# A change to a kernel

A Trainium2 kernel in Tile. Each change is traced through the code before it is run; then its result is given, and at the end why.

## The inputs

From the reference program:

~~~python
D_MODEL = 1024
BATCH = 1
SEQ = 2048
DEPTH = 2
DEC_BATCH = 8
DEC_SEQ = 1
PAST_LEN = 16384
PAGE_SIZE = 128
N_EVEN = (DEPTH + 1) // 2
N_ODD = DEPTH // 2
CONV_CH = D_MODEL // 2
CONV_K = 31
DN_HEAD_DIM = 128
DN_HEADS = (D_MODEL // 2) // DN_HEAD_DIM
DN_WIDTH = DN_HEADS * DN_HEAD_DIM
QKV_CH = 3 * DN_WIDTH
SC_K = 4
DN_CHUNK = 64
EVEN_IN = 3 * CONV_CH + QKV_CH + DN_WIDTH + 2 * DN_HEADS
EVEN_MIX = CONV_CH + DN_WIDTH
EVEN_SPLITS = (CONV_CH, 2 * CONV_CH, 3 * CONV_CH, 3 * CONV_CH + QKV_CH,
               3 * CONV_CH + QKV_CH + DN_WIDTH, 3 * CONV_CH + QKV_CH + DN_WIDTH + DN_HEADS)
POOL_WINDOWS = (2, 4, 8, 16)
POOL_WIDTH = D_MODEL
POOL_GROUP = POOL_WIDTH // len(POOL_WINDOWS)
POOL_BUF = max(POOL_WINDOWS) - 1
N_MEM = 256
XA_HEADS = 4
XA_HEAD_DIM = D_MODEL // XA_HEADS
XA_WIDTH = XA_HEADS * XA_HEAD_DIM
EPS = 1e-6
kernel_name = 'hybrid_conformer_deltanet_pool_decoder_step'
_first_inputs = setup_inputs
_narrow_inputs = setup_inputs
~~~

The reference program's inputs, by name, type and shape:

~~~text
x_prompt: float32 [1, 2048, 1024]
x_sample: float32 [8, 1, 1024]
state_conv_a: float32 [1, 8, 30, 512]
state_qkv_conv: float32 [1, 8, 3, 1536]
state_delta: float32 [1, 8, 4, 128, 128]
state_pool: float32 [1, 8, 15, 1024]
cache_mem_k: float32 [2, 8, 256, 4, 256]
cache_mem_v: float32 [2, 8, 256, 4, 256]
mem_prompt: float32 [1, 256, 1024]
norm_mix: float32 [2, 1024]
norm_xattn: float32 [2, 1024]
norm_final: float32 [1024]
w_in_even: float32 [1, 1024, 3592]
w_out_even: float32 [1, 1024, 1024]
dw_w: float32 [1, 31, 512]
dw_b: float32 [1, 512]
ln_a_g: float32 [1, 512]
ln_a_b: float32 [1, 512]
sc_w: float32 [1, 4, 1536]
a_log: float32 [1, 4]
dt_bias: float32 [1, 4]
dn_norm_g: float32 [1, 128]
w_in_odd: float32 [1, 1024, 2048]
w_pool: float32 [1, 4, 256, 256]
b_pool: float32 [1, 4, 256]
pool_scale: float32 [1, 1024]
w_out_odd: float32 [1, 1024, 1024]
w_xq: float32 [2, 1024, 1024]
w_xk: float32 [2, 1024, 1024]
w_xv: float32 [2, 1024, 1024]
w_xo: float32 [2, 1024, 1024]
~~~

## The kernel

This version passes the check below. Parts that the changes do not touch are left out, as marked.

~~~python
from contextlib import contextmanager
import numpy as np
import concourse.bass as bass
import concourse.tile as tile
from concourse import mybir
F32 = mybir.dt.float32
F32R = mybir.dt.float32r
I32 = mybir.dt.int32
AF = mybir.ActivationFunctionType
ALU = mybir.AluOpType
AX = mybir.AxisListType
PSUM = bass.MemoryType.PSUM
# ... lines 13 to 23 left out
class Pool:
    def __init__(self, F, p, bufs, base):
        self.F, self.p, self.bufs, self.hist, self.base = F, p, bufs, {}, base
        self.names = []
    def tile(self, shape, dtype, tag=None, name=None, bufs=None):
        kw = {}
        if tag is not None:
            kw["tag"] = tag
        if bufs is not None:
            kw["bufs"] = bufs
        h = self.hist.setdefault(tag or name, [])
        if len(h) >= (bufs or self.bufs):
            self.F.flush(h[0])
        t = self.p.tile(shape, dtype, name=name, **kw)
        self.names.append(t.tensor.name)
        self.F.slot[t.tensor.name] = self.base
        h.append(t.tensor.name)
        if len(h) > (bufs or self.bufs):
            self.F.slot[t.tensor.name] = self.F.last.get(h.pop(0), self.base)
        return t
class Flow:
# ... lines 45 to 82 left out
    def ready(self, ins, outs, eng):
# ... lines 84 to 86 left out
        for r in outs:
            n = r[0]
            if r[1] < 0:
                continue
# ... lines 91 to 93 left out
    def mark(self, ins, outs, eng, end, seen):
        for r in ins:
            lst = self.rd.setdefault(r[0], [])
            lst.append(r[1:] + (end, eng))
# ... lines 98 to 100 left out
        for r in outs:
# ... lines 102 to 104 left out
            lst.append(r[1:] + (seen, eng))
            self.last[r[0]] = max(self.last.get(r[0], 0.0), seen)
        self.cur = max(self.cur, seen)
    def _op(self, eng, cost, outs, ins, ins_=None):
# ... lines 109 to 139 left out
    def act_cost(in_, scale=1.0, bias=None, accum=None):
        return ((51.0 if in_.space == PSUM else 93.0) + (0.0 if isinstance(scale, float) else 93.0) +
                (0.0 if bias is None or isinstance(bias, float) else 93.0) + (0.0 if accum is None else 129.0))
    def act(self, out, in_, func, scale=1.0, bias=None, accum=None):
        self._op("act", fsz(out) / 1.2 + self.act_cost(in_, scale, bias, accum), [out, accum], [in_, scale, bias])
        kw = {}
        if bias is not None:
            kw["bias"] = bias
        if accum is not None:
            kw["accum_out"] = accum
        self.nc.scalar.activation(out=out, in_=in_, func=func, scale=scale, **kw)
    def copy(self, out, in_, scale=1.0):
        self.act(out, in_, AF.Copy, scale=scale)
    def move(self, out, in_, scale=None):
        n = fsz(out)
        if self.t["act"] + n / 1.2 + self.act_cost(in_, 1.0 if scale is None else scale) <= self.t["dve"] + n / 0.96 + 68:
            self.copy(out, in_, scale=1.0 if scale is None else scale)
        elif scale is None:
            self.vcopy(out, in_)
        else:
            self.ts(out, in_, scale, ALU.mult)
    def rows(self, out, in_, f):
        k, n = out.shape[1], out.shape[2]
        if self.t["act"] + k * (n / 1.2 + self.act_cost(in_, f)) <= self.t["dve"] + k * n / 0.96 + 68:
            for h in range(k):
                self.copy(out[:, h, :], in_[:, h, :], scale=f[:, h:h + 1])
# ... lines 166 to 171 left out
    def tt(self, out, a, b, op, eng="dve"):
        self._op(eng, fsz(out) / 0.96 + 68 if eng == "dve" else fsz(out) * 2.1 + 160, [out], [a, b])
        self._e(eng).tensor_tensor(out=out, in0=a, in1=b, op=op)
    def stt(self, out, a, s, b, op0, op1, accum=None, eng="dve", dep=0):
        c = 68 if isinstance(s, float) else 130
        self._op(eng, fsz(out) / 0.96 + c if eng == "dve" else fsz(out) * 2.1 + 160, [out, accum], [a, s, b])
        kw = {} if accum is None else {"accum_out": accum}
        self._e(eng).scalar_tensor_tensor(out=out, in0=a, scalar=s, in1=b, op0=op0, op1=op1, **kw)
# ... lines 180 to 187 left out
    def vcopy(self, out, in_, eng="dve"):
        self._op(eng, fsz(out) / 1.3 + 65, [out], [in_])
        self._e(eng).tensor_copy(out=out, in_=in_)
# ... lines 191 to 199 left out
    def memset(self, ap, v, eng="pool"):
# ... lines 201 to 211 left out
    def dma(self, out, in_, eng="sync"):
        load = in_.space == DRAM or out.space != DRAM
        here, there = (out, in_) if load else (in_, out)
        ni, no = here.tensor.name, there.tensor.name
        if self.pend:
            if load:
                self.flush(ni)
                self.flush(no)
            elif ni in self.pend and self.pend[ni][3]:
                self.flush(ni)
        t = self.ready([self.region(in_)], [self.region(out)], eng)
        if t > self.t["pe"]:
            names, t0, args, _ = self.pend.get(ni, (set(), 0.0, [], load))
            self.pend[ni] = names | {ni, no}, max(t, t0), args + [(out, in_, eng, t)], load
            if load:
                nb = 4
                for _, c in out.ap:
                    nb *= c
                self.cur = max(self.cur, max(t + 1125.0, self.ring) + nb / 360.0 + 900.0)
            else:
                self.cur = max(self.cur, t + 2000.0)
            return
        self._dma(out, in_, eng, t)
# ... lines 235 to 250 left out
        getattr(self.nc, eng).dma_start(out=out, in_=in_)
    def split(self, hi, lo, src, eng="dve", scale=1.0):
        self.copy(hi, src, scale=scale)
        self.tt(lo, src, hi.bitcast(F32), ALU.subtract, eng=eng)
    def spawn(self, gen, hi=1, front=False):
        item = [gen, 0.0, int(hi), None]
        i = 0
        while i < len(self.tasks) and (self.tasks[i][2] > item[2] or not front and self.tasks[i][2] == item[2]):
            i += 1
        self.tasks.insert(i, item)
# ... lines 261 to 271 left out
    def pump(self):
        moved = True
        while moved:
# ... lines 275 to 277 left out
            for item in self.tasks:
                if item[1] > self.t["pe"] or item[3] is not None and not item[3]():
                    continue
                if max(self.t["act"], self.t["dve"]) - self.t["pe"] > self.LIM[item[2]]:
                    continue
# ... lines 283 to 285 left out
    def until(self, cond):
        n = 0
        while not cond():
            self.t["pe"] += 100.0
            n += 1
            assert n < 100000, "nothing makes the condition true"
            yield
# ... lines 293 to 311 left out
class Res:
    def __init__(self, n):
        self.n = n
    def ok(self):
        return self.n > 0
    def take(self):
        assert self.n > 0
        self.n -= 1
    def give(self):
        self.n += 1
# ... lines 322 to 325 left out
def rsqrt(F, pool, y, x, n, tag, eng="dve"):
# ... lines 327 to 329 left out
    F.nc.vector.tensor_single_scalar(out=sh, in_=x.bitcast(I32), scalar=1, op=ALU.logical_shift_right)
    F.ts(y.bitcast(I32), sh, -1.0, ALU.mult, float(0x5F3759DF), ALU.add)
    for _ in range(3):
        F.tt(t, y, y, ALU.mult, eng=eng)
        F.stt(t, t, -0.5, x, ALU.mult, ALU.mult, eng=eng)
        F.stt(y, t, 1.5, y, ALU.add, ALU.mult, eng=eng)
def token_rstd(F, C, pool, ppool, acc, n, scale, tag):
    ncn = (n + 127) // 128
    ps = ppool.tile([128, 512], F32, tag="bg", name="ps_ss")
    for c in range(ncn):
        F.mm(ps[:, c * 64:(c + 1) * 64], acc[:, c * 128:(c + 1) * 128], C.ones[:, 0:64])
    x = pool.tile([128, ncn], F32, tag=tag + "x", name="ms")
    F.ts(x, ps[:, 0:ncn * 64].rearrange("p (c o) -> p c o", o=64)[:, :, 0], scale, ALU.mult, EPS, ALU.add)
# ... lines 343 to 345 left out
def spread(F, C, pool, ppool, r, n, tag, dg=None):
# ... lines 347 to 352 left out
    ps = ppool.tile([128, 512], F32, tag="bg", name="ps_bc")
# ... lines 354 to 368 left out
def split_steps(F, hi, lo, src):
    F.copy(hi, src)
# ... lines 371 to 373 left out
class Ring:
    def __init__(self, F, pool, n, raw, width=1024, lw=512, tag="r"):
        self.F, self.pool, self.n, self.nraw, self.width, self.lw, self.tag = F, pool, n, raw, width, lw, tag
        self.parts = width // lw
        self.src, self.first = [], {}
        self.tiles, self.raw, self.when, self.freed = {}, {}, {}, set()
# ... lines 380 to 383 left out
    def add(self, name, srcs, g=None, eng="sync"):
# ... lines 385 to 409 left out
        s, g, eng = self.src[self.nl // self.parts]
# ... lines 411 to 425 left out
    def loader(self):
        F, m = self.F, self.parts
        n = m * len(self.src)
        low = None
        for i in range(n):
# ... lines 431 to 445 left out
            if g is not None:
                q = 8 // m
                hk, rk = wk(hi, q), wk(r, q)
                for k in range(q):
                    F.copy(hk[:, k, :], rk[:, k, :], scale=g[:, q * h + k:q * h + k + 1])
# ... lines 451 to 455 left out
    def lower(self, b, h, hi, lo, r, g):
        def run():
            F = self.F
            if g is not None:
                q = 8 // self.parts
                hk, lk, rk = wk(hi, q), wk(lo, q), wk(r, q)
                for k in range(q):
                    F.stt(lk[:, k, :], rk[:, k, :], g[:, q * h + k:q * h + k + 1], hk[:, k, :].bitcast(F32), ALU.mult, ALU.subtract)
# ... lines 464 to 475 left out
def gates(F, C, cp, tp, bgp, D, st):
# ... lines 477 to 483 left out
    F.act(e, bl, AF.Exp, scale=-1.0)
# ... lines 485 to 491 left out
    F.act(e, e, AF.Exp, scale=-1.0)
# ... lines 493 to 498 left out
    F.stt(e, u, -1.0, e, ALU.add, ALU.subtract)
# ... lines 500 to 503 left out
    F.stt(x, x, 0.0, l, ALU.max, ALU.add)
# ... lines 505 to 507 left out
    pc = bgp.tile([128, 512], F32, tag="bg", name="ps_gc")
# ... lines 509 to 516 left out
    pt = bgp.tile([128, 512], F32, tag="bg", name="ps_gct")
    F.tr(pt[0:64, 0:128], st.gc, C.ident)
    gt = t("gct", (64, 128))
    F.copy(gt, pt[0:64, 0:128])
    F.dma(D.gc, gt)
    st.done.add("gates")
def phase1(F, C, I, D, st, P, R, mmp, bgp, loaders, mix, hp):
# ... lines 524 to 551 left out
    with F.tile_pool(name="x1", bufs=1, side="right") as xp:
        R.more = xp, NMORE, 33
        mh, ml = (x[:, :, 0:256] for x in ht[4])
        mdone, hfree = set(), Res(NX - 4)
        def memory():
            ms = []
            for q in range(4):
                m = xp.tile([128, 2, 256], F32, tag="x", name="mt", bufs=NX)
                F.dma(m, I["memT"][:, 2 * q:2 * q + 2, :])
                ms.append((m, F.cur))
# ... lines 562 to 565 left out
            for q, (m, t) in enumerate(ms):
# ... lines 567 to 569 left out
                F.copy(mh[:, c, :], m)
                yield
                F.tt(ml[:, c, :], m, mh[:, c, :].bitcast(F32), ALU.subtract)
                hfree.give()
            mdone.add(0)
        sums, xs, hdone = {}, {}, set()
        def loads():
            yield lambda: R.nl >= XSTART
            for t, (o, n) in enumerate(DT):
                for k in range(8):
                    yield hfree.ok
                    hfree.take()
# ... lines 582 to 586 left out
        def squares():
            for t, (o, n) in enumerate(DT):
                acc = xp.tile([128, ceil128(n)], F32, tag="acc", name="acc")
# ... lines 590 to 602 left out
                sums[t] = token_rstd(F, C, xp, bgp, acc, n, 1.0 / 1024, "n")
                yield
        def norms():
            for t, (o, n) in enumerate(DT):
                yield lambda: t in sums and (t < 4 or "kv" in sums)
                dg = xp.tile([128, 512], F32, tag="dg", name="dg", bufs=1)
                bc = yield from spread(F, C, xp, bgp, sums[t], n, "n", dg)
                for k in range(8):
                    x, _ = xs.pop((t, k))
                    F.stt(x, x, C.g_mix[:, 0, k:k + 1], bc[:, 0:n], ALU.mult, ALU.mult)
# ... lines 613 to 615 left out
                    F.copy(hs(t, 0, k), x)
                    yield
                    F.tt(hs(t, 1, k), x, hs(t, 0, k).bitcast(F32), ALU.subtract, eng=F.ve(n))
                    hfree.give()
# ... lines 620 to 627 left out
        def dense_start():
            yield from F.until(lambda: 0 in mdone)
            for b, (l, x, e) in enumerate(kvs):
                yield from F.until(lambda: R.has("kv", b))
# ... lines 632 to 637 left out
                F.copy(z[:, 0:256], ps[:, 0:256])
# ... lines 639 to 644 left out
            for t in range(5):
                yield from F.until(lambda: t in hdone)
                if t == 0:
                    F.copy(wbh[:, :, 0:8], wb)
                    F.tt(wbh[:, :, 8:16], wb, wbh[:, :, 0:8].bitcast(F32), ALU.subtract)
                for j in range(2):
                    yield from F.until(lambda: R.has("w", j))
                    yield from group(R.get("w", j), t, "z", j)
                yield from ba(t, wbh)
            R.free("w", 0)
            R.free("w", 1)
            yield from F.until(lambda: len(bdone) == 4)
        def ba(t, w):
            o, n = DT[t]
            ps = mmp.tile([128, 512], F32, tag="mm", name="ps_mm")
            for k in range(8):
                F.mm(ps[0:16, 0:n], w[:, k, :], hs(t, 0, k), start=(k == 0), stop=False)
            yield
            for k in range(8):
                F.mm(ps[0:8, 0:n], w[:, k, 0:8], hs(t, 1, k), start=False, stop=(k == 7))
            yield from F.until(lambda: len(bdone) >= min(t, 3))
            if t < 4:
                pas[0] = xp.tile([16, 520], F32, tag="pa", name="pa", bufs=1)
            c = 260 if t == 4 else 0
            F.copy(pas[0][:, c:c + n], ps[0:16, 0:n])
            if t != 3:
                F.spawn(ba2(min(t, 3), pas[0]), 2)
        def ba2(u, pa):
            yield
            ps = bgp.tile([128, 512], F32, tag="bg", name="ps_ba")
            for c in range(4):
                F.mm(ps[:, c * 64:(c + 1) * 64], pa[:, c * 128:c * 128 + 128], C.sel16)
            if u == 3:
                F.mm(ps[0:8, 256:320], pa[:, 512:520], C.sel16)
            yield
            F.copy(st.ba[:, 4 * u:4 * u + 4, :], ps[:, 0:256].rearrange("p (c o) -> p c o", o=64)[:, :, 0:8])
            if u == 3:
                F.copy(st.ba[0:8, 16, :], ps[0:8, 256:264])
            bdone.add(u)
        bdone, pas = set(), {}
        F.spawn(memory(), 2, front=True)
        F.spawn(loaders, 2, front=True)
        F.spawn(loads(), 1)
        F.spawn(squares(), 1)
        F.spawn(norms(), 1)
        for e in F.t:
            F.t[e] += 10000.0
        F.run(dense_start())
# ... lines 693 to 699 stand in the diff
        m = min(n, SEQ - o)
        if t == 0:
            gl[b] = ap.tile([128, 30 + SEQ], F32, tag="glu", name="glu", bufs=2)
            F.memset(gl[b][:, 0:30], 0.0)
        F.act(gl[b][:, 30 + o:30 + o + m], ps[:, 0:m], AF.Tanh, scale=0.5)
        if m < n:
            F.copy(st.ps[:, 4 + b, :], ps[:, m:n])
    def fin_val(b, t, n, ps):
        o = DT[t][0]
        m = min(n, SEQ - o)
        g = gl[b]
# ... lines 711 to 737 stand in the diff
        z = sop.tile([128, 512], F32, tag="so", name="so", bufs=2)
        F.act(z[:, 0:n], ps[:, 0:n], AF.Silu)
        F.dma(D.sg[b][:, o:o + n], z[:, 0:n])
    def fin_qkv(b, t, n, ps):
        o = DT[t][0]
        m = min(n, SEQ - o)
        if t < 4:
            rfree.take()
            r = bp.tile([128, 515], F32, tag="raw", name="raw", bufs=3)
            if t == 0:
                F.memset(r[:, 0:3], 0.0)
            else:
                F.vcopy(r[:, 0:3], rawt[b, t - 1][:, 512:515])
            rawt[b, t] = r
        q = 3 if t < 4 else 263
        r = rawt[b, min(t, 3)]
        F.copy(r[:, q:q + m], ps[:, 0:m])
        if m < n:
            F.copy(st.pq[:, b, :], ps[:, m:n])
            F.dma(D.o_qkv_p[b], r[:, 512:515])
        if t != 3:
            F.spawn(conv4(b, min(t, 3)), front=True)
    def conv4(b, t):
        yield qfree.ok
        qfree.take()
        r = rawt[b, t]
        acc = bp.tile([128, 512], F32, tag="qacc", name="qacc", bufs=2)
        F.copy(acc, r[:, 0:512], scale=C.scw[:, b, 0:1])
        for i in range(1, 4):
            F.stt(acc, r[:, i:i + 512], C.scw[:, b, i:i + 1], acc, ALU.mult, ALU.add)
        rfree.give()
        yield
        z = sop.tile([128, 512], F32, tag="so", name="so", bufs=2)
        F.act(z, acc, AF.Silu)
        F.dma(D.qkv[b][:, t * 512:(t + 1) * 512], z)
        qfree.give()
        qdone.add((b, t))
    fin = {"z": fin_z, "gate": fin_gate, "val": fin_val, "sg": fin_sg, "qkv": fin_qkv}
    def dense_main():
        i = 2
# ... lines 778 to 784 stand in the diff
                    yield from group(R.get("w", i + j), t, kind, b)
                    if t == 4:
                        R.free("w", i + j)
                if m is main[-1]:
                    if t:
                        P.close(f"h{t}")
                    st.done.add(f"h{t}")
            i += n
            if (kind, b) == ("z", 3):
                st.done.add("z")
    def tail():
# ... lines 796 to 802 stand in the diff
    F.spawn(tail(), 2)
    F.run(dense_main())
    P.close("so")
    st.done.add("so")
class Pools:
    def __init__(self, F):
        self.F, self.open = F, {}
    def __call__(self, name, bufs, **kw):
        self.open[name] = c = self.F.tile_pool(name=name, bufs=bufs, **kw)
        return c.__enter__()
    def close(self, *names):
        for n in names:
            self.open.pop(n).__exit__(None, None, None)
class Fill:
    def __init__(self, F, P, prev, mmp, I, D, C):
        self.F, self.P, self.mmp, self.D, self.C, self.wp = F, P, mmp, D, C, None
        self.units = [(l, hd, w) for l in range(2) for hd in range(4) for w in range(2)]
        R = self.R = Ring(F, prev.pool, 3, prev.nraw, 1024, 512, prev.tag)
        R.prev = prev
        self.RK = Ring(F, None, 2, 1, 512, 512, "k")
        for l, hd, which in self.units:
            e = slice(2 * hd, 2 * hd + 2)
            self.RK.add((l, hd, which), [(D.mv if which else D.mk)[l][2 * hd:2 * hd + 2]])
            R.add((l, hd, which), [I["w_xo" if which else "w_xqT"][l, e][:, :, 512 * f:512 * f + 512] for f in range(2)])
    def begin(self):
        self.wp = self.P("w2", 2, side="right")
        RK = self.RK
        RK.pool = RK.where[0][0] = self.wp
        yield from RK.loader()
    def run(self):
        F, R, D, C, mmp = self.F, self.R, self.D, self.C, self.mmp
        yield from F.until(lambda: self.wp is not None)
        RK, wp = self.RK, self.wp
        for i, u in enumerate(self.units):
            l, hd, which = u
            yield from F.until(lambda: RK.has(u, 0))
            kh, kl = (x.rearrange("p (e m) -> p e m", e=2) for x in RK.get(u, 0))
            for f in range(2):
                yield from F.until(lambda: R.has(u, f))
                w = R.get(u, f)
                for d2 in range(2):
                    g = wp.tile([128, 512], F32, tag="gv", name="gv", bufs=2)
                    ps = mmp.tile([128, 512], F32, tag="mm", name="ps_mm")
                    yield from F.until(lambda: F.slot.get(ps.tensor.name, 0.0) <= F.t["pe"] + 300.0)
                    if which == 0:
# ... lines 848 to 856 left out
                        for j in range(2):
                            db = 2 * d2 + j
                            c = slice(256 * j, 256 * j + 256)
                            F.move(g[:, c], ps[:, c], scale=C.g_x[:, l, 4 * f + db:4 * f + db + 1])
# ... lines 861 to 875 left out
def phase2(F, C, I, D, st, P, fill, hp, mmp, bgp, after):
    cq = sq = dx = lp = None
    left = {}
    def ps4():
        return bgp.tile([128, 4, 128], F32, tag="bg", name="ps_bg")
    def ps8():
        return bgp.tile([128, 8, 64], F32, tag="bg", name="ps_bg")
# ... lines 883 to 894 left out
    slots, vfree = Res(SL), Res(3)
    nxt = [0]
    done = {"A": set(), "T": set(), "L": set(), "S": {-1}, "N": set(), "P": set(), "U": set()}
# ... lines 898 to 906 left out
    def prep(n):
        yield lambda: nxt[0] == n and cq and (n < 4 or dx) and slots.n >= 2 - n % 2 and (n < SL or n // 2 - (SL+1)//2 in done["T"])
        nxt[0] += 1
        slots.take()
# ... lines 911 to 913 left out
        X.A = X.A2[:, n % 2]
# ... lines 915 to 933 left out
        for h in range(4):
            F.act(dec[:, h, :], dec[:, h, :], AF.Exp, bias=gate["gc"][:, h, n:n + 1])
# ... lines 936 to 939 left out
        F.stt(br[:, 8:12], br[:, 4:8], -1.0, gate["egc"][:, :, n], ALU.mult, ALU.mult)
# ... lines 941 to 950 left out
        for h in range(4):
            F.stt(X.A[:, h, :], pa[:, h, :], br[:, 4 + h:5 + h], dec[:, h, :], ALU.mult, ALU.mult)
        yield vfree.ok
        vfree.take()
# ... lines 955 to 962 left out
        F.stt(a16, ad[:, :, 16:32], m16[:, 1:2], a16, ALU.mult, ALU.add)
# ... lines 964 to 969 left out
        F.cur = t
# ... lines 971 to 974 left out
        done["A"].add(n)
# ... lines 976 to 988 left out
        vfree.give()
        done["P"].add(n)
    def inv16(t):
        yield lambda: inext[0] == t and done["A"] >= {2 * t, 2 * t + 1} and (t < 1 + NI or t - 1 - NI in done["U"])
# ... lines 993 to 997 left out
        F.select(out=x, in_=x, pattern=[[1, 16], [-1, 16]], compare_op=ALU.not_equal, fill=1.0, base=0, channel_multiplier=0)
# ... lines 999 to 1010 left out
        done["T"].add(t)
    def levels(t):
        yield lambda: lp and t in done["T"]
        U = A = hu[2 * t].A2.rearrange("p c h j -> p (c h) j")
# ... lines 1015 to 1019 left out
        done["U"].add(t)
# ... lines 1021 to 1029 left out
        F.move(b0, ps[:, :, 0:16], scale=m16[:, 0:1])
# ... lines 1031 to 1060 left out
        for o in (0, 64):
            F.move(U[o:o + 32, :, o + 32:o + 64], ps[o:o + 32, :, 0:32], scale=-1.0)
        yield b3free.ok
        b3free.take()
# ... lines 1065 to 1077 left out
        b3free.give()
        F.move(U[0:64, :, 64:128], ps[0:64], scale=-1.0)
        yield
        done["L"] |= {2 * t, 2 * t + 1}
    b3free, oq, ofree = Res(1), {}, Res(3)
# ... lines 1083 to 1086 left out
    def scan():
        yield lambda: sq
        S = [sq.tile([128, 128], F32, name=f"S{h}") for h in range(4)]
# ... lines 1090 to 1092 left out
        for n in range(16):
            yield lambda: n in done["L"]
# ... lines 1095 to 1099 left out
            for h in range(4):
                F.stt(x[:, h, :], pk[:, h, :], X.br[:, 8 + h:9 + h], X.bv[:, h, :], ALU.mult, ALU.add)
# ... lines 1102 to 1110 left out
            F.copy(vn, pv)
            yield ofree.ok
            ofree.take()
# ... lines 1114 to 1116 left out
            for h in range(4):
                F.stt(S[h], S[h], gate["gl"][:, h, n:n + 1], pd[:, h, :], ALU.mult, ALU.add)
# ... lines 1119 to 1122 left out
            if n + 2 < 16:
                qn.append(load_q(n + 2))
# ... lines 1125 to 1127 left out
            done["S"].add(n)
            slots.give()
# ... lines 1130 to 1132 left out
    def onorms(i):
        for n in range(i, 16, 2):
# ... lines 1135 to 1145 left out
            F.stt(os, os, 1.0 / 128, ss[:, 0:4], ALU.mult, ALU.add)
# ... lines 1147 to 1154 left out
            F.stt(z, pt, C.dng[:, 0:1], z, ALU.mult, ALU.mult)
            F.dma(D.b[n // 2].rearrange("h p t -> p h t")[:, :, 128 * (n % 2):128 * (n % 2) + 128], z)
            ofree.give()
            done["N"].add(n)
# ... lines 1159 to 1163 left out
    F.spawn(scan(), 2)
    for i in range(NL):
        F.spawn(every(levels, i, NL, 8), 2)
    for i in range(NI):
        F.spawn(every(inv16, i, NI, 8), 2)
    for i in range(2):
        F.spawn(onorms(i), 1)
    for i in range(NP):
        F.spawn(every(prep, i, NP), 2)
    def places():
        nonlocal cq, sq, dx, lp
        yield lambda: st.done >= {"h1", "tail"}
        cq = P("d2", 1, side="right")
        yield lambda: "h2" in st.done
        sq = P("s2", 1, side="right")
        F.spawn(fill.begin(), 2, front=True)
        yield lambda: "h3" in st.done
        lp = P("l2", 1, side="right")
        yield lambda: st.done >= {"h4", "so"}
        dx = P("d3", 1, side="right")
        yield lambda: len(done["P"]) == 16 and len(done["U"]) == 8
        P.close("h0")
        after.begin(mmp, bgp, done["N"])
        after.R.where[1][0] = P("ring", 1)
        yield lambda: len(done["L"]) == 16 and 13 in done["S"] and "fill" in st.done
        P.close("d3", "l2", "w2")
        after.W.p2 = P("work2", 1)
    def late():
        P.close("bg2", "mm2", "s2", "d2", "const1")
    def run():
        F.LIM = (1500.0, 3800.0, 1000000000.0)
        F.run(fill.run())
        st.done.add("fill")
        F.run(F.until(lambda: after.W is not None and after.W.p2 is not None))
        F.LIM = (2000.0, 6000.0, 1e9)
        after.go(lambda: len(done["N"]) == 16, late)
    F.spawn(places(), 2)
# ... lines 1201 to 1204 left out
def load_cols(F, dst, src, g, eng="sync"):
# ... lines 1206 to 1210 left out
class Work:
    def __init__(self, F, p, mmp, bgp):
        self.F, self.p, self.mmp, self.bgp = F, p, mmp, bgp
        self.p2 = self.sp = self.tpp = None
        self.xbuf, self.mbuf, self.sq = Res(1), Res(1), Res(1)
    def pair(self, w, n):
        return tuple(self.p2.tile([128, 8, n], F32R, tag=w + s, name=w + s, bufs=1) for s in "hl")
    def t(self, tag, shape, bufs=1):
# ... lines 1219 to 1221 left out
def square_sum(F, W, x, n, acc=None, last=True, eng="pool"):
    new = acc is None
    if new:
        acc = W.t("sqb", [128, 2, n])
# ... lines 1226 to 1241 left out
def tok_rstd(F, C, W, acc, n, scale):
    return token_rstd(F, C, W.p, W.bgp, acc, n, scale, "w")
def tok_spread(F, C, W, r, n):
    return spread(F, C, W.p, W.bgp, r, n, "w", dg=W.t("sqq", [128, ceil128(n)]))
def mm3(F, R, W, name, j, x, n):
    yield from F.until(lambda: R.has(name, j))
# ... lines 1248 to 1253 left out
def e2(F, C, W, I, D, st, R, bdone, over, grow, spawn):
# ... lines 1255 to 1257 left out
    ln, used = {}, set()
    def norm():
        for g in range(NG):
# ... lines 1261 to 1268 left out
            ps = W.bgp.tile([128, 512], F32, tag="bg", name="ps_mean")
            F.mm(ps[:, 0:n], C.ones, cs)
            F.stt(c, ps[:, 0:n].unsqueeze(1).to_broadcast([128, 4, n]), -1.0 / 512, c, ALU.mult, ALU.add)
# ... lines 1272 to 1279 left out
            for q in range(4):
                F.act(c[:, q, :], c[:, q, :], AF.Silu, scale=C.lng[:, q:q + 1], bias=C.lnb[:, q:q + 1])
            ln[g] = c
    def prep():
        for g in range(NG):
# ... lines 1285 to 1296 left out
            yield lambda: W.p2 is not None and res.ok()
            res.take()
# ... lines 1299 to 1308 left out
    def dense():
        xr = {(0, h): load_x(0, h) for h in range(2)}
        grown = False
        def wait(cond):
            nonlocal grown
            yield from F.until(lambda: cond() or not grown and over())
            if not grown and over():
                grow()
                grown = True
                yield from F.until(cond)
        for g in range(NG):
# ... lines 1320 to 1322 left out
            for j in range(8):
                yield from wait(lambda: R.has("wo_e", j))
                ps = yield from mm3(F, R, W, "wo_e", j, m, n)
                if j == 7:
                    res.give()
# ... lines 1328 to 1330 left out
                if q == 3:
                    F.dma(D.x1[g][:, 4 * h:4 * h + 4, :], x)
                    if g == 0:
                        F.copy(st.xs[:, 4 * h:4 * h + 4, :], x[:, :, 256:264])
# ... lines 1335 to 1339 left out
            st.done.add(("x", 0, g))
            if g == 0:
                yield from wait(lambda: grown)
                spawn()
    F.spawn(norm(), 1)
    return prep(), dense()
def attn(F, C, W, D, st, R, l, xin, xout):
    fin = xout is None
    gname, vname = f"G{l}", f"VW{l}"
    tfree = Res(1)
    ready, PT, tdone, ydone, ys, Ps = {}, {}, [], set(), {}, {}
    def prep():
        for g in range(NG):
            acc, ch = None, []
            yield lambda: ("x", l, g) in st.done
            for h in range(2):
# ... lines 1356 to 1358 left out
                if h == 0:
                    res = W.xbuf if g == 0 else W.mbuf
                    yield res.ok
                    res.take()
                    xs = W.pair("x" if g == 0 else "m", 256)
                    yield W.sq.ok
                    W.sq.take()
# ... lines 1366 to 1369 left out
            W.sq.give()
# ... lines 1371 to 1373 left out
    def softmax(i, hf, sc, r16):
# ... lines 1375 to 1382 left out
        P = Ps[i]
        for h in range(2):
            F.act(P[:, 2 * hf + h, :], sc[:, h, :], AF.Exp, scale=r16, bias=nb[:, h:h + 1], accum=sm[:, h:h + 1])
# ... lines 1386 to 1389 left out
        yield lambda: i // 2 in PT and tfree.ok()
        tfree.take()
# ... lines 1392 to 1399 left out
        F.copy(ph[:, q, t], ps)
        yield
        F.tt(pl[:, q, t], ps, ph[:, q, t].bitcast(F32), ALU.subtract)
        tdone.append(i)
# ... lines 1404 to 1406 left out
        tfree.give()
    def dense_s(g):
        yield from F.until(lambda: g in ready)
        (xh, xl), r16 = ready.pop(g)
        for i in (2 * g, 2 * g + 1):
            t = slice(128 * (i % 2), 128 * (i % 2) + 128)
            for hf in range(2):
# ... lines 1414 to 1416 left out
                for a, b in ((xh, 0), (xl, 0), (xh, 1)):
                    for k in range(8):
                        if i == 0:
                            yield from F.until(lambda: R.has(gname, k))
# ... lines 1421 to 1424 left out
                F.spawn(softmax(i, hf, sc.rearrange("p (h m) -> p h m", h=2), r16[:, i % 2:i % 2 + 1]), 2)
            if i % 2:
                (W.xbuf if g == 0 else W.mbuf).give()
# ... lines 1428 to 1434 left out
    def load_y(g):
        y = []
        for h in range(2):
            t = W.t(ytags(g)[h], [128, 4, 256])
            F.dma(t, xin[g][:, 4 * h:4 * h + 4, 0:256])
            y.append(t)
        return y
    def dense_pv(g):
        if fin and 0 < g < NG - 1:
            yield from F.until(lambda: g - 1 in ydone)
        yield from F.until(lambda: len(tdone) == 4 * g + 4)
        y = ys.pop(g) if g in ys else load_y(g)
        p = PT[g]
        for j in range(8):
            yield from F.until(lambda: R.has(vname, j))
# ... lines 1450 to 1453 left out
            if j == 7:
                (W.xbuf if g < NG - 1 else W.mbuf).give()
# ... lines 1456 to 1462 left out
        st.done.add(("x", "o", g))
        if fin:
            F.spawn(final(g, y), 1)
        elif g + 1 < NG:
            ys[g + 1] = load_y(g + 1)
    def final(g, y):
        yield W.sq.ok
        W.sq.take()
        acc = None
# ... lines 1472 to 1477 left out
        W.sq.give()
        for j in range(8):
            h, q = j // 4, j % 4
            F.stt(y[h][:, q, :], y[h][:, q, :], C.g_fin[:, j:j + 1], ps[:, 0:256], ALU.mult, ALU.mult)
# ... lines 1482 to 1486 left out
    def new_pt(g):
        res = W.xbuf if g < NG - 1 else W.mbuf
        yield from F.until(res.ok)
        res.take()
# ... lines 1491 to 1503 left out
def odd_u(F, C, W, I, D, st, R, rr):
    ready, rdone = {}, {}
    S = NSP()
    S.udone = S.pdone = S.zdone = -1
    def prep():
        for g in range(NG):
            n = gn(g)
            yield lambda: ("x", "o", g) in st.done and (g > 0 or "s0" in st.done)
            res = W.xbuf if g % 2 == 0 else W.mbuf
            acc = None
            for h in range(2):
# ... lines 1515 to 1518 left out
                if h == 0:
                    yield res.ok
                    res.take()
# ... lines 1522 to 1553 left out
    def pools():
        for v in range(4 * NG):
# ... lines 1556 to 1572 left out
            F.stt(z32[:, :, 0:256], z32[:, :, 0:256], 1.0 / w, u[:, :, 15:271], ALU.mult, ALU.subtract)
            if g == 0:
                q = slice(2 * gi, 2 * gi + 2)
                F.tt(S.ss[:, q], S.ss[:, q], S.us[:, q], ALU.add)
                F.stt(z32[:, :, 256:264], S.ss[:, q], 1.0 / w, S.us[:, q], ALU.mult, ALU.subtract)
            yield
            F.copy(S.zh[:, v % 2, :, 0:n], z32)
# ... lines 1580 to 1583 left out
    def dense_z(v):
        yield from F.until(lambda: S.pdone >= v)
# ... lines 1586 to 1588 left out
        yield from F.until(lambda: R.has("wp", 1))
        for j in range(2):
# ... lines 1591 to 1600 left out
            F.act(z[:, j, :], ps[:, 0:n], AF.Identity, scale=C.psc[:, q:q + 1], bias=C.pbs[:, q:q + 1])
# ... lines 1602 to 1605 left out
    def dense():
        yield from F.until(lambda: 0 in ready)
        setup()
        F.spawn(pools(), 2)
        for v in range(4 * NG):
            g, gi = v // 4, v % 4
            n = gn(g)
            if gi == 0:
                yield from F.until(lambda: g in ready)
                xs, res = ready.pop(g)
            yield from F.until(lambda: S.pdone >= v - 2)
            u = S.u[:, v % 2]
            F.copy(u[:, :, 0:15], S.halo[:, 2 * gi:2 * gi + 2, :])
            for j in range(2):
                q = 2 * gi + j
                ps = yield from mm3(F, R, W, "wu", q, xs, n)
                if q == 7:
                    res.give()
                yield from F.until(lambda: g in rdone)
# ... lines 1625 to 1630 left out
            F.copy(S.halo[:, 2 * gi:2 * gi + 2, :], u[:, :, 256:271])
# ... lines 1632 to 1634 left out
    def end():
# ... lines 1636 to 1641 left out
        st.done.add("ou")
    return prep(), dense(), end
def odd_g(F, C, W, D, st, R, rr, before, spawn):
    ready = {}
    def prep():
        for g in range(NG):
            n = gn(g)
            for h in range(2):
                x = W.t("f", [128, 4, n])
                F.dma(x, D.x2[g][:, 4 * h:4 * h + 4])
                if h == 0:
                    yield W.xbuf.ok
                    W.xbuf.take()
# ... lines 1655 to 1663 left out
    def dense():
        yield from F.until(lambda: 0 in ready)
        xs, rb = ready.pop(0)
        first = []
        for j in range(2):
            ps = yield from mm3(F, R, W, "wg", j, xs, gn(0))
            first.append(ps)
# ... lines 1671 to 1684 left out
        mdone = set()
        def gate(g, j, ps, rb, m, n):
# ... lines 1687 to 1697 left out
            F.copy(m[0][:, j, :], s)
# ... lines 1699 to 1703 left out
        for g in range(NG):
            n = gn(g)
            if g:
                yield from F.until(lambda: g in ready)
                xs, rb = ready.pop(g)
            for j in range(8):
# ... lines 1710 to 1713 left out
                if j == 0:
                    yield from F.until(W.mbuf.ok)
                    W.mbuf.take()
                    m = W.pair("m", n)
                if j == 7:
                    W.xbuf.give()
                yield from F.until(lambda: 8 * g + j < 2 or 8 * g + j - 2 in mdone)
                F.spawn(gate(g, j, ps, rb, m, n), 2)
# ... lines 1722 to 1724 left out
            for js in ((0, 1, 2), (3,), (4,), (5,), (6,), (7,)):
                o, st_ = (late, 6) if len(js) > 1 else (order, 8)
                pss = {j: W.ps() for j in js}
                for a in range(0, 24, st_):
                    for j in js:
                        yield from F.until(lambda: R.has("wo_o", j))
                        w = [wk(t) for t in R.get("wo_o", j)]
                        for i, (x, y, k) in enumerate(o[a:a + st_]):
                            if j < 3:
                                yield from F.until(lambda: 8 * g + k in mdone)
                            F.mm(pss[j][:, 0:n], w[x][:, k, :], m[y][:, k, :], start=(a + i == 0), stop=(a + i == 23))
                        yield
                for j in js:
                    h, q = j // 4, j % 4
                    x = xr[g, h]
                    if j == 7:
                        W.mbuf.give()
# ... lines 1742 to 1744 left out
                    if q == 3:
                        F.dma(D.x3[g][:, 4 * h:4 * h + 4, :], x)
                        if g == 0:
                            F.copy(st.xs[:, 4 * h:4 * h + 4, :], x[:, :, 256:264])
# ... lines 1749 to 1751 left out
            st.done.add(("x", 1, g))
            if g == 0:
                spawn()
# ... lines 1755 to 1759 left out
def colsum(F, C, bgp, x, n):
    ps = bgp.tile([128, 512], F32, tag="bg", name="ps_cs")
    F.mm(ps[:, 0:n], C.ones, x)
    return ps[:, 0:n]
def sample_mix(F, C, p, bgp, I, D, st):
    def t(shape, name):
        return p.tile(shape, F32, name="m_" + name, bufs=1)
    def sig(out, x, name):
        F.act(out, x, AF.Exp, scale=-1.0)
        F.ts(out, out, 1.0, ALU.add)
        F.recip(out, out)
    def t2(shape, tag, bufs=1):
# ... lines 1772 to 1780 left out
    def load(i):
        S = t2([128, 512], "S", 3)
# ... lines 1783 to 1788 left out
        nxt.append((cs, F.cur))
# ... lines 1790 to 1792 left out
    for b in range(4):
        cs, F.cur = nxt.pop(0)
# ... lines 1795 to 1798 left out
        F.tt(tp, cs, C.dww[:, b].unsqueeze(1).to_broadcast([128, 8, 31]), ALU.mult)
        F.red(c[:, b, :], tp, ALU.add)
        load(b + 2)
    F.stt(c, c, 2.0, C.dwb.unsqueeze(2).to_broadcast([128, 4, 8]), ALU.mult, ALU.add)
# ... lines 1803 to 1805 left out
        qs, F.cur = nxt.pop(0)
# ... lines 1807 to 1822 left out
    ps = colsum(F, C, bgp, sq, 64)
# ... lines 1824 to 1829 left out
    F.stt(kq[:, 1, :], s64[:, 0:32], 128 ** -0.5, r[:, 0:32], ALU.mult, ALU.mult)
# ... lines 1831 to 1837 left out
    ps = bgp.tile([128, 512], F32, tag="bg", name="ps_be")
    F.mm(ps[:, 0:64], C.ones[0:8, :], dg.rearrange("p a b c -> p (a b c)"))
    be = t([128, 2, 32], "be")
# ... lines 1841 to 1845 left out
    ps = colsum(F, C, bgp, kd, 32)
    F.vcopy(kd, ps)
    o = t([128, 32], "o")
    Sq, free, ready = {}, Res(3), []
    def loads():
        for e in range(8):
            yield free.ok
            free.take()
            S = t2([128, 512], "S", 3).rearrange("p (a b) -> p a b", a=4)
# ... lines 1855 to 1858 left out
    def steps(i):
        for e in range(i, 8, 2):
# ... lines 1861 to 1867 left out
            ps = bgp.tile([128, 512], F32, tag="bg", name="ps_ks")
# ... lines 1869 to 1878 left out
            ready.append(e)
            yield
            ps = bgp.tile([128, 512], F32, tag="bg", name="ps_vb")
            F.mm(ps, C.ones, dd.rearrange("p a b -> p (a b)"))
            for j in range(4):
                F.stt(S[:, j, :], ps[:, 128 * j:128 * j + 128], kq[:, 0, 4 * e + j:4 * e + j + 1], S[:, j, :], ALU.mult, ALU.add)
# ... lines 1885 to 1887 left out
            free.give()
    F.spawn(loads(), 2)
    F.spawn(steps(0), 2)
    F.spawn(steps(1), 2)
    yield lambda: len(ready) == 8
    zs = t([128, 4, 8], "zs")
    yield lambda: "z" in st.done
# ... lines 1895 to 1897 left out
    ps = colsum(F, C, bgp, kd, 32)
# ... lines 1899 to 1901 left out
    F.stt(o, o, C.dng[:, 0:1], zs.rearrange("p a b -> p (a b)"), ALU.mult, ALU.mult)
    F.dma(D.b[0].rearrange("h p t -> p h t")[:, :, 256:264], o.rearrange("p (a b) -> p a b", a=4))
    yield lambda: free.n == 3
    st.done.add("mix")
def sample_attn(F, C, W, I, D, st, l):
    E = "gpsimd"
    p, bgp = W.sp, W.bgp
    def t(shape, name, bufs=1):
# ... lines 1910 to 1917 left out
    ps = colsum(F, C, bgp, s8, 8)
# ... lines 1919 to 1925 left out
    def rows(x, w, hi):
# ... lines 1927 to 1930 left out
        def load(i):
            if i < 16:
                b = big()
                F.dma(b, w[i % 8][:, 512 * (i // 8):512 * (i // 8) + 512], eng=E)
                nxt.append((b, F.cur))
                F.now()
        load(0)
        for hf in range(2):
            acc = t([16, 512], "acc")
            for k in range(8):
# ... lines 1941 to 1950 left out
                ps = bgp.tile([128, 512], F32, tag="bg", name="ps_row")
# ... lines 1952 to 1961 left out
    if l:
        yield W.sq.ok
        W.sq.take()
    for x in rows(hs, I["w_xq_n"][l], place("sqb" if l else "rb")):
        if x is None:
            yield
            continue
        hf, acc = x
# ... lines 1970 to 1976 left out
    if l:
        W.sq.give()
    yield
    sc = t([128, 2, 32], "sc")
    for tok in range(8):
        for hf in range(2):
# ... lines 1983 to 1985 left out
            for mb in range(2):
# ... lines 1987 to 1989 left out
                for h in range(2):
                    j = kt_[:, 256 * h:256 * h + 256]
                    col = 4 * tok + 2 * hf + h
                    F.stt(j, kt_[:, 256 * h:256 * h + 256], 1.0, qb[:, 256 * h:256 * h + 256], ALU.mult, ALU.mult,
                          accum=sc[:, mb, col:col + 1])
    yield
    ps = bgp.tile([128, 512], F32, tag="bg", name="ps_sct")
# ... lines 1997 to 2001 left out
    P = t([32, 512], "acc")[:, 0:256]
    sm = t([32, 1], "sm")
    F.act(P, ps[0:32, 0:256], AF.Exp, scale=1.0 / 16, bias=mx, accum=sm)
    F.recip(sm, sm)
    F.ts(P, P, sm, ALU.mult)
    F.dma(D.sp[l], P, eng=E)
    yield
    oT = t([128, 8, 8], "oT")
    for tok in range(8):
        for hf in range(2):
            pb = big()
            F.dma(pb, D.sp[l][4 * tok + 2 * hf:4 * tok + 2 * hf + 2, :].rearrange("h m -> (h m)").unsqueeze(0).to_broadcast([128, 512]), eng=E)
            for db in range(2):
# ... lines 2015 to 2017 left out
                for h in range(2):
                    j = vt[:, 256 * h:256 * h + 256]
                    e = 2 * (2 * hf + h) + db
                    F.stt(j, vt[:, 256 * h:256 * h + 256], 1.0, pb[:, 256 * h:256 * h + 256], ALU.mult, ALU.mult,
                          accum=oT[:, e, tok:tok + 1])
    yield
    if l:
        yield lambda: ("x", 1, 7) in st.done
    for x in rows(oT, I["w_xo"][l], place("rb")):
        if x is None:
            yield
            continue
        hf, acc = x
        yield
        ps = bgp.tile([128, 512], F32, tag="bg", name="ps_ot")
# ... lines 2033 to 2038 left out
    if l == 0:
        F.dma(D.x2[0][:, :, 256:264], st.xs, eng=E)
        st.done.add("s0")
# ... lines 2042 to 2045 left out
    ps = colsum(F, C, bgp, s8, 8)
# ... lines 2047 to 2050 left out
    F.dma(D.o_y_s, hs, eng=E)
    st.done.add("s1")
class NS_:
    pass
def consts(F, tc, I, cp, p1):
    nc = F.nc
    C = NS_()
    C.ones = cp.tile([128, 128], F32, name="ones")
    F.memset(C.ones, 1.0)
    z = p1.tile([128, 128], F32, name="zeros")
    C.zeros = z
    F.memset(z, 0.0)
    C.ident = cp.tile([128, 128], F32, name="ident")
    F.select(out=C.ident, in_=z, pattern=[[-1, 128]], compare_op=ALU.not_equal, fill=1.0, base=0, channel_multiplier=1)
    C.sel16 = p1.tile([16, 64], F32, name="sel16")
    F.select(out=C.sel16, in_=z[0:16, 0:64], pattern=[[-1, 64]], compare_op=ALU.not_equal, fill=1.0, base=0, channel_multiplier=1)
    F.select(out=C.sel16, in_=C.sel16, pattern=[[-1, 64]], compare_op=ALU.not_equal, fill=1.0, base=-8, channel_multiplier=1)
# ... lines 2068 to 2071 left out
    C.g_mix = vec("g_mix", [128, 2, 8], I["norm_mix"], cp)
    C.dww = vec("dww", [128, 4, 31], I["dw_w"])
    C.dwb = vec("dwb", [128, 4], I["dw_b"])
    C.scw = vec("scw", [128, 12, 4], I["sc_w"])
    F.ts(C.dww, C.dww, 0.5, ALU.mult)
    C.tri = p1.tile([128, 128], F32, name="tri")
    dn = p1.tile([128, 3], F32, name="dn")
    C.dng, C.m16 = dn[:, 0:1], dn[:, 1:3]
    F.dma(C.dng, I["dn_g"])
    e8 = C.tri[:, 0:8]
    F.select(out=e8, in_=C.ones[:, 0:8], pattern=[[-16, 8]], compare_op=ALU.is_ge, fill=0.0, base=0, channel_multiplier=1)
    F.select(out=e8, in_=e8, pattern=[[16, 8]], compare_op=ALU.is_ge, fill=0.0, base=15, channel_multiplier=-1)
    F.red(C.m16, e8.rearrange("p (b s) -> p s b", s=2), ALU.add)
    F.select(out=C.tri, in_=C.ones, pattern=[[1, 128]], compare_op=ALU.is_ge, fill=0.0, base=0, channel_multiplier=-1)
    C.negm = C.zeros
    F.select(out=C.negm, in_=C.zeros, pattern=[[-1, 128]], compare_op=ALU.is_ge, fill=-1e30, base=0, channel_multiplier=1)
    C.dtb = vec("dtb", [128, 4], I["dt_bias"].to_broadcast([128, 4]))
    C.alog = vec("alog", [128, 4], I["a_log"].to_broadcast([128, 4]))
# ... lines 2090 to 2095 left out
    C.g_x = vec("g_x", [128, 2, 8], I["norm_xattn"])
    C.lng = vec("lng", [128, 4], I["ln_a_g"])
    C.lnb = vec("lnb", [128, 4], I["ln_a_b"])
    C.psc = vec("psc", [128, 8], I["pool_scale"])
    C.pbs = vec("pbs", [128, 8], I["b_pool"])
    F.tt(C.pbs, C.pbs, C.psc, ALU.mult)
    C.g_fin = vec("g_fin", [128, 8], I["norm_final"])
NR = 1
class Rest:
    def __init__(self, F, C, P, I, D, st):
        self.F, self.C, self.P, self.I, self.D, self.st, self.W = F, C, P, I, D, st, None
    def ring(self, prev):
        C, D, I = self.C, self.D, self.I
# ... lines 2109 to 2120 left out
    def begin(self, mmp, bgp, bdone):
        F, C, D, I, st, R = self.F, self.C, self.D, self.I, self.st, self.R
        wp = self.P("work", 1)
        W = self.W = Work(F, wp, mmp, bgp)
        rr = wp.tile([128, NG, 3], F32, name="rr")
        def smp(l):
            return lambda: F.spawn(sample_attn(F, C, W, I, D, st, l), 0)
# ... lines 2128 to 2133 left out
        F.spawn(chain(*[p for p, d in self.parts]), 1)
    def go(self, over, close):
        F = self.F
# ... lines 2137 to 2140 left out
    def grow(self):
        P, W = self.P, self.W
        self.close()
        W.mmp, W.tpp, W.bgp = P("wmm", 5, space=PSUM), P("wtp", 1, space=PSUM), P("wbg", 2, space=PSUM)
        W.sp = P("smp", 1, side="right")
        self.R.where[2][0] = P("ring2", 1)
def build(nc, tc, I, O):
    F = Flow(nc, tc)
    D = NS_()
    with F.tile_pool(name="dr", bufs=1, space=DRAM) as dr, F.tile_pool(name="const", bufs=1) as cp, tc.manual_schedule():
        st = NS_()
        D.qkv = dr.tile([12, 128, SEQ], F32, name="d_qkv")
        D.z = dr.tile([4, 128, NT], F32, name="d_z")
        D.c = dr.tile([4, 128, NT], F32, name="d_c")
        D.sg = dr.tile([4, 128, NT], F32, name="d_sg")
        D.o_conv_a_p = [O["conv_a_p"][b * 128:(b + 1) * 128, :] for b in range(4)]
        D.o_qkv_p = [O["qkv_p"][b * 128:(b + 1) * 128, :] for b in range(12)]
        D.mk = [O["mem_k_p"][l] for l in range(2)]
        D.mv = [O["mem_v_p"][l] for l in range(2)]
        D.gc = dr.tile([64, 128], F32, name="d_gc")
        D.A = [dr.tile([2, 8, 16, 4, 16], F32, name=f"d_A{t}") for t in range(8)]
        D.T = [dr.tile([2, 8, 16, 4, 32], F32, name=f"d_T{t}") for t in range(8)]
        D.b = [dr.tile([4, 128, gn(g)], F32, name=f"d_b{g}") for g in range(NG)]
        D.G = [dr.tile([8, 128, 1024], F32, name=f"d_G{l}") for l in range(2)]
        D.VW = [dr.tile([8, 128, 1024], F32, name=f"d_VW{l}") for l in range(2)]
        D.x1 = [dr.tile([128, 8, gn(g)], F32, name=f"d_x1_{g}") for g in range(NG)]
        D.x2 = [dr.tile([128, 8, gn(g)], F32, name=f"d_x2_{g}") for g in range(NG)]
        D.x3 = [dr.tile([128, 8, gn(g)], F32, name=f"d_x3_{g}") for g in range(NG)]
        D.zp = [dr.tile([128, 8, gn(g)], F32, name=f"d_zp_{g}") for g in range(NG)]
        D.sq = [dr.tile([8, 1024], F32, name=f"d_sq{l}") for l in range(2)]
        D.sp = [dr.tile([32, 256], F32, name=f"d_sp{l}") for l in range(2)]
        D.o_y = [O["y_p"][g] for g in range(NG)]
        D.o_y_s = O["y_s"]
# ... lines 2174 to 2188 left out
        st.done = set()
        consts2(F, C, I, cp)
        P = Pools(F)
        P.open["const1"] = p12
        fp, mmp, bgp = P("wf", 1), P("mm2", 3, space=PSUM), P("bg2", 5, space=PSUM)
# ... lines 2194 to 2197 left out
        delta = phase2(F, C, I, D, st, P, fill, hp, mmp, bgp, rest)
        phase1(F, C, I, D, st, P, R, mmp, bgp, chain(R.loader(), fill.R.loader(), rest.ring(fill.R)),
               lambda p: sample_mix(F, C, p, bgp, I, D, st), hp)
# ... lines 2201 to 2268 left out
~~~

## The check

Each version is built for the chip and then run in the instruction-level simulator with its race detector on. The run must end, and the outputs must be finite and agree with the reference within bounds. A version can fail by a data race, a semaphore race, a deadlock, NaN or inf, wrong values, a read of memory that it has not written, or a refusal by the build. The simulator fills memory that was never written with NaN and refuses most reads of bytes that still belong to an earlier tile. Tile gives a tile its slot at its first write; tiles of one tag take their slots in the order in which the code first writes them, while other ready work may be reordered; a deadlock over slots is found when the kernel is built.

## Change 1, to the kernel above

~~~diff
--- before.py
+++ after.py
@@ -693,7 +693,7 @@
     ap, bp = P("a1", 1, side="right"), P("b1", 1, side="right")
     gl = {}
     rawt = {}
-    conv_q, cdone, qdone = Res(2), set(), set()
+    conv_q, conv_p, cdone, qdone = Res(2), Res(1), set(), set()
     rfree, qfree = Res(3), Res(2)
     def fin_gate(b, t, n, ps):
         o = DT[t][0]
@@ -711,27 +711,34 @@
         F.stt(g[:, 30 + o:30 + o + m], g[:, 30 + o:30 + o + m], 1.0, ps[:, 0:m], ALU.add, ALU.mult)
         if m < n:
             F.copy(st.ps[:, b, :], ps[:, m:n])
-        if t == 1:
-            F.spawn(conv31(b, 0))
+        if t in (0, 1, 2, 4):
+            F.spawn(conv31(b, min(t, 3)))
         if t == 4:
             tail = ap.tile([128, 30], F32, tag="tail", name="tail")
             F.copy(tail, g[:, SEQ:SEQ + 30], scale=0.5)
             F.dma(D.o_conv_a_p[b], tail)
-            F.spawn(conv31(b, 1))
     def conv31(b, u):
-        yield conv_q.ok
-        conv_q.take()
+        alone = (4 * b + u) % 3 == 2
+        q = conv_p if alone else conv_q
+        yield q.ok
+        q.take()
         g = gl[b]
-        acc = ap.tile([128, 1024], F32, tag="cacc", name="cacc", bufs=2)
-        o = 1024 * u
-        F.act(acc, g[:, o:o + 1024], AF.Identity, scale=C.dww[:, b, 0:1], bias=C.dwb[:, b:b + 1])
+        o = 512 * u
+        if alone:
+            acc = ap.tile([128, 512], F32, tag="pacc", name="pacc", bufs=2)
+        else:
+            acc = bgp.tile([128, 512], F32, tag="bg", name="ps_cv")
+        F.act(acc, g[:, o:o + 512], AF.Identity, scale=C.dww[:, b, 0:1], bias=C.dwb[:, b:b + 1])
         yield
         for i in range(1, 31):
-            F.stt(acc, g[:, o + i:o + i + 1024], C.dww[:, b, i:i + 1], acc, ALU.mult, ALU.add)
-            if i % 2 == 0:
+            out = acc
+            if i == 30 and not alone:
+                out = ap.tile([128, 512], F32, tag="cacc", name="cacc", bufs=2)
+            F.stt(out, g[:, o + i:o + i + 512], C.dww[:, b, i:i + 1], acc, ALU.mult, ALU.add, eng="pool" if alone else "dve")
+            if alone or i % 4 == 0:
                 yield
-        F.dma(D.c[b][:, o:o + 1024], acc)
-        conv_q.give()
+        F.dma(D.c[b][:, o:o + 512], out)
+        q.give()
         cdone.add((b, u))
     def fin_sg(b, t, n, ps):
         o = DT[t][0]
@@ -778,7 +785,7 @@
         for m in main[1:]:
             (kind, b), n = m[0], len(m)
             if kind == "gate" and b > 1:
-                yield from F.until(lambda: (b - 2, 1) in cdone)
+                yield from F.until(lambda: cdone >= {(b - 2, u) for u in range(4)})
             for t in range(5):
                 for j, (kind, b) in enumerate(m):
                     yield from F.until(lambda: R.has("w", i + j) and (kind != "qkv" or t == 4 or rfree.ok()))
@@ -796,7 +803,7 @@
         yield lambda: len(qdone) == 48 and "gates" in st.done
         P.close("b1")
         F.spawn(mix(P("m2", 1, side="right")), 2)
-        yield lambda: len(cdone) == 8 and "mix" in st.done
+        yield lambda: len(cdone) == 16 and "mix" in st.done
         P.close("m2", "a1")
         st.done.add("tail")
     F.spawn(gates(F, C, None, bp, bgp, D, st), 1)
~~~

### Trace

1. The diff, hunk by hunk.
   - Hunk 1 adds a counter `conv_p = Res(1)`.
   - Hunk 2, `fin_val`: spawns `conv31(b, min(t, 3))` at t in (0, 1, 2, 4) instead of two half-length tasks.
   - Hunk 2, `conv31`: 512 columns per unit. Units with `(4 * b + u) % 3 == 2` run on "pool" in SBUF tag "pacc". The others accumulate in a PSUM tile of tag "bg" and write the last tap to SBUF tag "cacc". The yield cadence changes.
   - Hunk 3: the gate of block b waits for four cdone entries of b - 2.
   - Hunk 4: `tail` waits for 16 entries.

2. Is each window written before it is read? Unit u reads `g[:, o + i:o + i + 512]` for i up to 30, so columns 512u to 512u+541.
   - `ba` puts t = 4 at column 260 of a 520-wide tile, and `fin_qkv` uses q = 263 at t = 4. So the token tiles are 512, 512, 512, 260, 260, and t = 4 starts at 1796.
   - u = 0 reads 0..541: `memset(gl[b][:, 0:30], 0.0)` covers 0..29, and t = 0 writes 30..541.
   - u = 1 reads 512..1053, and t = 1 ends at 1053. u = 2 reads 1024..1565, and t = 2 ends at 1565.
   - u = 3 reads 1536..2077. With m = 252, t = 4 writes 1826..2077, and t = 3 has written the part before.
   - The spawn stands after the stt that finishes the tile, so those writes are traced before the conv reads. Exact to the column.

3. Are the outputs complete? u = 0..3 write `D.c[b][:, 512u:512u+512]`, 2048 columns in all, as the two 1024 halves did. `min(t, 3)` gives 3 for t = 4, and t = 3 spawns nothing. Four blocks give 16 distinct pairs, which matches `len(cdone) == 16`.

4. Operands of a PSUM unit.
   - The first ACT writes fp32 to PSUM from SBUF, with scale and bias pointers in SBUF.
   - Taps 1..29: in0 is glu in SBUF, in1 is acc in PSUM, out is acc. One tensor input comes from PSUM, which is what the Trainium skill's PSUM page allows a VectorE instruction, and fp32 is a legal write there. 512 fp32 is exactly one bank.
   - At i = 30, out is the new "cacc" tile in SBUF, in1 is still acc, and the DMA reads `out`. No DMA touches PSUM.
   - Taps in place read and write the same element in one stream, as the old SBUF form did.

5. Operands of a pool unit. acc is "pacc" in SBUF, and glu and `C.dww` are SBUF too, so GpSimd never meets PSUM. `out = acc` is set on every trip and the `i == 30 and not alone` branch is skipped, so the DMA reads pacc after 30 taps. `F.stt` already has an `eng` argument with a pool cost, and `_e(eng)` picks the engine. The scalar is a [128, 1] pointer; whether every pool form of this instruction is accepted by the builder is not in the printed lines, which leaves some residual risk. Every core reads and writes its own partitions, and dependencies through the tile are tracked.

6. Counters and tags.
   - The pool units are indices 2, 5, 8, 11, 14: (0,2), (1,1), (2,0), (2,3), (3,2). The other eleven use `conv_q`, two at a time.
   - `q` is bound per generator, so take and give hit the same Res.
   - cacc has bufs 2, first written at tap 30. A third such write waits for an earlier DMA, which depends on nothing later.
   - pacc has bufs 2 with one user at a time, so the next unit's ACT overlaps at most one output DMA.

7. glu reuse. bufs = 2, so block 2's memset takes block 0's slot. The old wait on `(b - 2, 1)` covered the last half only; the new one demands `{(b - 2, u) for u in range(4)}`, necessary now that pool units may finish out of order. `b` in the lambda is read while the wait runs, before the inner `for j, (kind, b)` loop rebinds it. The tail copy of `g` is traced at t = 4, before block b + 2 starts. All readers are therefore issued before the slot's next writer.

8. Could the "bg" banks deadlock? build opens "bg2" with 5 slots, and a conv tile now lives across about eight yields. Who else takes bg meanwhile?
   - The squares, spread and `ba2` uses belong to the x1 stage, before `fin_val` runs.
   - `gates` takes ps_gc and ps_gct.
   - `prep` and the rest of phase 2 need `cq`, and `places` opens it only after `st.done >= {"h1", "tail"}`; "tail" itself needs all 16 convs.
   - It holds one tile, a colsum or `ps_be`, or one tile in each of two `steps` tasks.

   Two conv tiles plus two or three short ones stay within five slots held at once.

9. Follow-up: if slots were handed out strictly in rotation, five younger bg tiles during one conv's life would need its slot before its last taps are issued. Two parallel convs plus gates give roughly four. `mix` could exceed that if a PSUM conv were still running after the 48th qkv unit. A conv is about 31 taps of some 0.66 us, and the eleven PSUM units total about 220 us of DVE, while the gate waits keep blocks 0 and 1 well ahead. The position of the kinds in `main` is left out. Slots described as coming from a free pool make even that overlap harmless. The risk remains without a shown failure.

10. PSUM collisions: ACT writes acc once, then DVE alone uses that bank until the tile is released; live tiles have separate banks and Tile orders accesses of two engines to one bank. The next bg user in that bank waits for the tap at i = 30, which is the last accessor.

11. Space: cacc was 2 × 4096 B = 8192 B per partition. Now cacc is 2 × 2048 and pacc 2 × 2048, again 8192 B. PSUM pools are unchanged: 3 + 5 banks = 8.

12. Arithmetic order is unchanged: tap 0 with bias, then taps 1..30 in fp32, so values should match. No new semaphore is written by hand.

13. Weighing: every window, count and operand traced closes. The riskiest new access is the long-lived PSUM accumulator in tag "bg"; phase 2's gate on `st.done >= {"h1", "tail"}` and the limit `conv_q = Res(2)` keep its slots available. A slot deadlock with `mix`, or a refusal of the pool form, are the remaining possibilities. The forecast is a pass.

Verdict before the run: it passes the check (chance of passing: 74 in 100).

### Result

The version was refused by the build.

~~~text
ValueError: I-2950: Engine Pool is invalid for TensorScalarPtr instruction. Must be DVE. A scalar_tensor_tensor runs only on the Vector engine (DVE), and the compiler refuses the program. Use nc.vector.scalar_tensor_tensor
  line 283, in pump: self._step(item)
  line 266, in _step: w = next(item[0])
  line 737, in conv31: F.stt(out, g[:, o + i:o + i + 512], C.dww[:, b, i:i + 1], acc, ALU.mult, ALU.add, eng="pool" if alone else "dve")
  line 179, in stt: self._e(eng).scalar_tensor_tensor(out=out, in0=a, scalar=s, in1=b, op0=op0, op1=op1, **kw)
~~~

## Trying a fix

I-2950 refuses a TensorScalarPtr instruction on engine Pool: `scalar_tensor_tensor` runs only on the Vector engine. Line 737 in `conv31` passes `eng="pool" if alone else "dve"`, and line 179 in `stt` hands that engine to the builder. The index `(4 * b + u) % 3 == 2` is first true at index 2, unit (0,2), so its first tap asks for the refused form. The change's `eng=` argument set this off; step 5 left the point open. An `eng` argument in the helper does not make the form legal. A repair that keeps both the multiply and the add on Pool must supply them in forms Pool runs. Two `tensor_tensor` calls do so with the weight broadcast, and keep the five units off the Vector engine. Other printed `stt` calls default to "dve"; `rsqrt` forwards its own default, also "dve".

~~~diff
--- before.py
+++ after.py
@@ -726,5 +726,6 @@
         o = 512 * u
         if alone:
-            acc = ap.tile([128, 512], F32, tag="pacc", name="pacc", bufs=2)
+            acc = ap.tile([128, 512], F32, tag="pacc", name="pacc", bufs=1)
+            tmp = ap.tile([128, 512], F32, tag="ptmp", name="ptmp", bufs=1)
         else:
             acc = bgp.tile([128, 512], F32, tag="bg", name="ps_cv")
@@ -735,5 +736,9 @@
             if i == 30 and not alone:
                 out = ap.tile([128, 512], F32, tag="cacc", name="cacc", bufs=2)
-            F.stt(out, g[:, o + i:o + i + 512], C.dww[:, b, i:i + 1], acc, ALU.mult, ALU.add, eng="pool" if alone else "dve")
+            if alone:
+                F.tt(tmp, g[:, o + i:o + i + 512], C.dww[:, b, i:i + 1].to_broadcast([128, 512]), ALU.mult, eng="pool")
+                F.tt(acc, acc, tmp, ALU.add, eng="pool")
+            else:
+                F.stt(out, g[:, o + i:o + i + 512], C.dww[:, b, i:i + 1], acc, ALU.mult, ALU.add)
             if alone or i % 4 == 0:
                 yield
~~~

No printed call then sends `scalar_tensor_tensor` to Pool. The product tile costs 2048 B per partition, paid for by one "pacc" buffer instead of two, so the total stays 8192 B. `conv_p = Res(1)` gives both single buffers one user, and the next unit's first write waits only for an output DMA already traced. Each core stays on its own partitions. The main remaining risk is a hidden second fault: a slot deadlock between long-lived "bg" tiles and `mix`. Chance of passing: 77 in 100.

The patched version passed the check.

The pass confirms that Pool takes both `tensor_tensor` forms, the broadcast weight included, and that no slot deadlock with `mix` appears; the patched version was not run on a chip. The patch cures the fault and keeps the five units on Pool. It gives up the fused tap there and the second "pacc" buffer, so a unit's first write can no longer overlap the previous output DMA. That buffer cut was not tested alone.

## Why change 1 failed

The rule comes from the message: a `scalar_tensor_tensor` is accepted on the Vector engine only. Before the change `conv31` called `F.stt` without an `eng` argument, so the default "dve" kept its taps legal. The "pool" choice and its price inside `stt` are the helper's own code and say nothing of what the builder accepts.

On a chip. The build refuses this version, so no program exists and nothing reaches a chip.

The trace in hindsight. Step 5 met the right line but did not settle it. It took the `eng` argument "with a pool cost" in `stt` as support, then left the legality of the instruction on Pool as "residual risk".

The printed code gave a hint: no printed call of `F.stt` outside the change names an engine, except those in `rsqrt`, which forward its own `eng`, default "dve". By contrast `tt` issues a plain `tensor_tensor`, an operation that the Trainium skill's GPSIMD page describes on that engine. That contrast suggests the doubt but does not prove the rule.

Step 13 named a refusal of the pool form as a remaining possibility, yet said that every operand traced closes and ranked the PSUM accumulator as the riskiest access. The first was false for the pool form that step 5 had left open, and the forecast of a pass was wrong. Step 6 was right about "pacc": with two buffers and one user at a time its reuse was safe, and the patched version passes with one. The doubts of steps 8 and 9 about the "bg" slots were not met: the patched version keeps the same "bg" accumulators and passed.

To carry over. When a change moves an instruction to another engine, check that the build accepts that instruction there: an `eng` parameter and a cost in a wrapper show nothing. A `scalar_tensor_tensor` is accepted on DVE only.
